# Transformer trunk with gated feed-forward, state-space and attention mixers

A Trainium2 kernel in Tile, and a series of changes to it. Each change is traced through the code, then its result is given.

The kernel keeps six 128-row activation tiles in SBUF and passes them through four gated feed-forward stages and two mixers, with a norm before each. In the feed-forward stages and the projections, each matmul operand is split into a high part and a remainder, and TensorE accumulates three products of the parts in PSUM; the eleven pairs of gate and up weight blocks, and the first ten pairs of down blocks, go through a seven-product block scheme. Weights arrive through a generator that `take` consumes in a fixed order, with `look` pairs prefetched into seven `whl` slots. Large activations share nine `big` slots, and the tile framework derives all waits from the traced reads and writes. In the first mixer, the data of the state-space path is rearranged by way of the DRAM tiles `Ud` and `Yd`.

## The inputs

The reference program's inputs, by name, type and shape:

~~~text
x_prompt: float32 [1, 512, 1024]
x_sample: float32 [1, 256, 1024]
norm_ffn: float32 [2, 2, 1024]
w_ffn_gate: float32 [2, 2, 1024, 2816]
w_ffn_up: float32 [2, 2, 1024, 2816]
w_ffn_down: float32 [2, 2, 2816, 1024]
norm_mix: float32 [2, 1024]
w_in_even: float32 [1, 1024, 2048]
s5_lam_re: float32 [1, 2, 32, 64]
s5_lam_im: float32 [1, 2, 32, 64]
s5_log_dt: float32 [1, 2, 32]
s5_b_re: float32 [1, 2, 32, 64, 16]
s5_b_im: float32 [1, 2, 32, 64, 16]
s5_c_re: float32 [1, 2, 32, 16, 64]
s5_c_im: float32 [1, 2, 32, 16, 64]
s5_d: float32 [1, 512]
s5_w_glu: float32 [1, 512, 512]
s5_b_glu: float32 [1, 512]
na_rpb: float32 [1, 8, 15, 31]
w_out_even: float32 [1, 1024, 1024]
w_in_odd: float32 [1, 1024, 1536]
gqa_sink: float32 [1, 16]
w_out_odd: float32 [1, 1024, 1024]
t5_table: float32 [32, 16]
norm_final: float32 [1024]
~~~

## The kernel

This version passes the check below. Parts that the changes do not touch are left out, as marked.

~~~python
import math
from collections import deque
from contextlib import ExitStack
from itertools import chain
import numpy as np
import concourse.bass as bass
import concourse.tile as tile
from concourse import mybir
from concourse.masks import make_identity
F32 = mybir.dt.float32
F32R = mybir.dt.float32r
I32 = mybir.dt.int32
AF = mybir.ActivationFunctionType
ALU = mybir.AluOpType
PSUM = bass.MemoryType.PSUM
DRAM = bass.MemoryType.DRAM
P = 128
DM = 1024
KM = DM // P
NP, NS = 512, 256
NT = NP + NS
DFF = 2816
NF = DFF // P
EPS = 1e-6
NEG = -1e30
GW = 64
RP, RS = NP // GW, NS // GW
CH = 8
NCH = NT // CH
NCP = NP // CH
G = 32
TILES = [4, 5, 0, 1, 2, 3]
MAGIC = 12582912.0
NA_Q = [(0, 128, 0, 256), (128, 128, 64, 256), (256, 128, 192, 256), (384, 128, 256, 256),
        (512, 128, 512, 160), (640, 128, 608, 160)]
NA_V = [(0, 128), (128, 128), (64, 128), (192, 128), (320, 128), (256, 128), (384, 128),
        (512, 128), (640, 32), (608, 128), (736, 32)]
NA_CH = [(0, 1), (2, 3), (3, 4), (5, 6), (7, 8), (9, 10)]
class Trunk:
    def __init__(self, ctx, tc, a, y_p, y_s):
        self.tc, self.nc, self.a, self.y_p, self.y_s = tc, tc.nc, a, y_p, y_s
        nc = self.nc
        self.cp = ctx.enter_context(tc.tile_pool(name="cp", bufs=1))
        self.xp = ctx.enter_context(tc.tile_pool(name="xp", bufs=1))
        self.wp = ctx.enter_context(tc.tile_pool(name="wp", bufs=1))
        self.pp = ctx.enter_context(tc.tile_pool(name="pp", bufs=8, space=PSUM))
        self.dp = ctx.enter_context(tc.tile_pool(name="dp", bufs=1, space=DRAM))
        self.ident = self.cp.tile([P, P], F32, name="ident")
        make_identity(nc, self.ident)
        warm = self.cp.tile([P, 1], F32, name="one")
# ... lines 51 to 53 left out
        self.x = [self.xp.tile([P, DM], F32, name=f"x{t}", tag=f"x{t}") for t in range(6)]
# ... lines 55 to 57 left out
    def warm(self, after):
        w = self.cp.tile([P, 1], F32, tag="warm", name="warm", bufs=2)
        self.nc.scalar.activation(w, after, AF.Sqrt, bias=self.one, scale=0.0)
    def ps(self):
        return self.pp.tile([P, 512], F32, tag="ps", name="ps")
    def raw(self, src=None):
        r = self.wp.tile([P, 1024], F32, tag="raw", name="raw", bufs=7)
        if src is not None:
            self.nc.sync.dma_start(r, src)
        return r
    def big(self, shape, dt=F32, name="big"):
        return self.wp.tile(shape, dt, tag="big", name=name, bufs=9)
    def split(self, hl, lo, src):
        nc = self.nc
        nc.scalar.copy(hl, src)
        nc.vector.tensor_sub(lo, src, hl.bitcast(F32))
    def part(self, src):
        w = self.wp.tile([P, 2, 512], F32R, tag="whl", name="whl", bufs=7)
        self.split(w[:, 0], w[:, 1], src)
        return w
    def weights(self):
        v = self.nc.vector
        def block(n, *at):
            r = self.raw(self.a[n][at])
            for e in range(2):
                yield (n, *at, e), self.part(r[:, e * 512 : (e + 1) * 512])
        def down(q, b):
            k = lambda z: ("w_down", q, b, z)
            r1, r2 = (self.raw(self.a["w_down"][q, 2 * b + f]) for f in range(2))
            b11, b12, b21, b22 = r1[:, :512], r1[:, 512:], r2[:, :512], r2[:, 512:]
            yield k("11"), self.part(b11)
            t1 = self.wp.tile([P, 512], F32, tag="st", name="st", bufs=2)
            v.tensor_sub(t1, b12, b11)
            v.tensor_sub(b12, b22, b12)
            v.tensor_sub(b11, b22, t1)
            yield k("t2"), self.part(b11)
            yield k("t3"), self.part(b12)
            v.tensor_sub(b12, b21, b11)
            yield k("t4"), self.part(b12)
            yield k("21"), self.part(b21)
            yield k("t1"), self.part(t1)
            yield k("22"), self.part(b22)
        def quad(n, q, b):
            k = lambda z: (n, q, b, z)
            r1 = self.raw(self.a[n][q, 2 * b])
            a11, a12 = r1[:, :512], r1[:, 512:]
            yield k("11"), self.part(a11)
            yield k("12"), self.part(a12)
            r2 = self.raw(self.a[n][q, 2 * b + 1])
            a21, a22 = r2[:, :512], r2[:, 512:]
            s1 = self.wp.tile([P, 512], F32, tag="st", name="st", bufs=2)
            v.tensor_add(s1, a21, a22)
            v.tensor_sub(a21, a11, a21)
            v.tensor_sub(a11, s1, a11)
            yield k("s2"), self.part(a11)
            yield k("s1"), self.part(s1)
            yield k("s3"), self.part(a21)
            v.tensor_sub(a12, a12, a11)
            yield k("s4"), self.part(a12)
            yield k("22"), self.part(a22)
        def fast(q):
            both = ("w_gate", "w_up")
            first, second = ([quad(n, q, b) for n in both] for b in range(2))
            for z in first * 2 + second * 2 + first * 5:
                yield next(z)
            for b in range(1, NF // 2):
                pair = second if b == 1 else [quad(n, q, b) for n in both]
                yield from woven(b, chain(*pair), down(q, b - 1))
            for c in (NF - 2, NF - 1):
                yield from block("w_down", q, c)
        def out(n, kb, half):
            for e in range(2):
                yield from block(n, half, 2 * kb + e)
        yield from fast(0)
        for f in [0, 1, 2, 3] + [4 + e + h for h in range(4) for e in (8, 0, 4)]:
            yield from block("w_in_even", f)
        yield from out("w_out_even", 1, 0)
        for f in range(2):
            yield from block("s5_wg", f)
        for kb, half in ((1, 1), (0, 0), (0, 1)):
            yield from out("w_out_even", kb, half)
        yield from fast(1)
        yield from fast(2)
        for f in (8, 9):
            yield from block("w_in_odd", f)
        for e in range(2):
            yield from block("w_v_odd", e)
        for f in range(8):
            yield from block("w_in_odd", f)
        for kb, half in ((0, 0), (0, 1), (1, 0), (1, 1)):
            yield from out("w_out_odd", kb, half)
        yield from fast(3)
    def fetch(self, n):
        while len(self.queue) < n:
            w = next(self.stream, None)
            if w is None:
                return
            self.queue.append(w)
    def take(self, *key):
        self.fetch(1)
        k, w = self.queue.popleft()
        assert k == key, (k, key)
        self.fetch(self.look)
        return w
    def norm_half(self, t, out):
        ss = self.cp.tile([P, 4], F32, tag="ss", name="ss", bufs=6)
        self.nc.scalar.activation(out[:, 0:512], self.x[t][:, 0:512], AF.Square, accum_out=ss[:, 0:1])
        self.nc.gpsimd.tensor_scalar(ss[:, 1:2], ss[:, 0:1], 1.0 / DM, EPS, ALU.mult, ALU.add)
        return ss
    def norm_rows(self, t, gb, out, ss, parts=1):
        nc = self.nc
        nc.scalar.activation(out[:, 512:1024], self.x[t][:, 512:1024], AF.Square, accum_out=ss[:, 2:3])
        nc.scalar.activation(ss[:, 3:4], ss[:, 2:3], AF.Sqrt, bias=ss[:, 1:2], scale=1.0 / DM)
        nc.vector.reciprocal(ss[:, 0:1], ss[:, 3:4])
        for e in range(parts):
            c = slice(e * DM // parts, (e + 1) * DM // parts)
            nc.vector.scalar_tensor_tensor(out[:, c], self.x[t][:, c], ss[:, 0:1], gb[:, c], ALU.mult, ALU.mult)
    def gain(self, row):
        gb = self.raw()
        self.nc.sync.dma_start(gb, row.partition_broadcast(P))
        return gb
    def gemm(self, o, w, act, k0, n, kk=range(KM), last=KM - 1):
        for k in kk:
            for j, i in ((0, 0), (0, 1), (1, 0)):
                self.nc.tensor.matmul(o, w[k // 4][:, j, k % 4 * P : (k % 4 + 1) * P], act[i][k // 4][:, k % 4, k0 : k0 + n],
                                      start=k == 0 and (j, i) == (0, 0), stop=k == last and (j, i) == (1, 0))
    def ffn(self, q, norm, tail, extra=None):
        nc = self.nc
        v = nc.vector
        B = norm.B
        H = NT // 2
        with ExitStack() as ctx:
            fp = ctx.enter_context(self.tc.tile_pool(name=f"ffn{q}", bufs=1))
            room = self.big([P, 2, 4, H], name="hct")
            h3 = fp.tile([P, 3, 2, H], F32R, tag="h3", name="h3")
            hs = {z: h3[:, i] for i, z in enumerate(("11", "12", "22"))}
            extra = extra(fp, room[:, 1, 2:].rearrange("p a n -> p (a n)")) if extra else iter(())
            def ct():
                return fp.tile([P, H], F32, tag="ct", name="ct", bufs=5)
            def at(f, t):
                return room[:, 0, 2 * f + t]
            def prod(o, w, z, first):
                for k in range(4):
                    for j, i in ((0, 0), (0, 1), (1, 0)):
                        nc.tensor.matmul(o, w[:, j, k * P : (k + 1) * P], B[z][:, i, k], start=first and k == 0 and (j, i) == (0, 0),
                                         stop=k == 3 and (j, i) == (1, 0), skip_group_check=True)
            def quad(n, b, use):
                z = {}
                def get(k):
                    return self.take(n, q, b, k)
                def bank():
                    return self.ps()[:, :H]
                def p1():
                    z["b"] = bank()
                    prod(z["b"], get("11"), "11", True)
                    z["p1"] = room[:, 1, (2 if b == 1 else 0) + (n == "w_up")]
                    nc.scalar.copy(z["p1"], z["b"])
                def p2():
                    o = bank()
                    prod(o, get("12"), "21", True)
                    v.tensor_add(z["p1"], o, z["p1"])
                    if b != 1:
                        use(0, 0, z["p1"])
                def p6():
                    if b == 1:
                        use(0, 0, z["p1"])
                    prod(z["b"], get("s2"), "t2", False)
                    z["u2"] = ct()
                    nc.scalar.copy(z["u2"], z["b"])
                def p5():
                    z["c"] = bank()
                    prod(z["c"], get("s1"), "t1", True)
                    z["r5"] = ct()
                    nc.scalar.copy(z["r5"], z["c"])
                def p7():
                    prod(z["b"], get("s3"), "t3", False)
                    v.tensor_add(z["r5"], z["b"], z["r5"])
                    use(1, 1, z["r5"])
                def p3():
                    prod(z["c"], get("s4"), "22", False)
                    v.tensor_add(z["u2"], z["c"], z["u2"])
                    use(0, 1, z["u2"])
                def p4():
                    prod(z["b"], get("22"), "t4", False)
                    use(1, 0, z["b"])
                return [p1, p2, p6, p5, p7, p3, p4]
            def gate(f, t, o):
                nc.scalar.activation(at(f, t), o, AF.Silu)
            def put(z, src):
                self.split(hs[z][:, 0], hs[z][:, 1], src)
            def up(b):
                last = b == NF // 2 - 1
                sums = {}
                def use(f, t, o):
                    h = at(f, t)
                    v.tensor_mul(h, o, h)
                    if (f, t) != (0, 1):
                        put(f"{t + 1}{f + 1}", h)
                    if (f, t) == ((1, 0) if b == 0 else (0, 1)):
                        h = at(0, 1)
                        if "s1" not in hs:
                            hb = self.big([P, 4, 2, H], F32R, name="hl")
                            hs.update({f"s{i + 1}": hb[:, i] for i in range(4)})
                        if last:
                            hs["21"] = hs["s1"]
                            put("21", h)
                            return
                        sums.update(s1=ct(), s2=ct())
                        v.tensor_add(sums["s1"], h, at(1, 1))
                        v.tensor_sub(h, at(0, 0), h)
                        v.tensor_sub(sums["s2"], sums["s1"], at(0, 0))
                        put("s2", sums["s2"])
                        put("s3", h)
                        put("s1", sums["s1"])
                    if (f, t) == (1, 0) and not last:
                        v.tensor_sub(at(1, 0), at(1, 0), sums["s2"])
                        put("s4", at(1, 0))
                return use
            def down(b):
                z = {}
                def step(h, w, bank, first, i, j):
                    w = self.take("w_down", q, b, w)
                    for n in range(3):
                        if first:
                            z[bank, n] = self.ps()
                        o = z[bank, n]
                        for m, (a, c) in enumerate(((0, 0), (1, 0), (0, 1))):
                            nc.tensor.matmul(o, hs[h][:, c, n * P : (n + 1) * P], w[:, a], start=first and m == 0, stop=m == 2,
                                             skip_group_check=True)
                        xs = self.x[TILES[3 * i + n]][:, j * 512 : (j + 1) * 512]
                        if (i, j) == (1, 0) or (i, j, n) == (0, 0, 0):
                            v.scalar_tensor_tensor(xs, o, 0.5, xs, ALU.mult, ALU.add)
                        else:
                            y = fp.tile([P, 512], F32, tag="y", name="y", bufs=5)
                            nc.scalar.activation(y, o, AF.Copy, scale=0.5)
                            nc.gpsimd.dma_start(xs, y, accum_op=ALU.add)
                return [lambda s=s: step(*s) for s in (
                    ("11", "11", "b", True, 0, 0), ("s2", "t2", "b", False, 0, 1), ("s3", "t3", "b", False, 1, 1),
                    ("22", "t4", "b", False, 1, 0), ("12", "21", "a", True, 0, 0), ("s1", "t1", "c", True, 1, 1),
                    ("s4", "22", "c", False, 0, 1))]
            def pair(b):
                return quad("w_gate", b, gate), quad("w_up", b, up(b))
            g, u = pair(0)
            g1, u1 = pair(1)
            self.look = 4
            rest = norm.rest()
            for s in (norm.turn, g[0], u[0], norm.turn, g[1], u[1], g1[0], u1[0], g1[1], u1[1]):
                s()
            next(rest)
            for z in zip(g[2:], u[2:]):
                if z[0] is not g[2]:
                    next(rest, None)
                for s in z:
                    s()
            for b in range(1, NF // 2):
                g, u = (z[2:] for z in (g1, u1)) if b == 1 else pair(b)
                for s in woven(b, g + u, iter(down(b - 1))):
                    s()
                    if b > 1:
                        next(extra, None)
            for _ in extra:
                pass
            self.warm(at(1, 0)[:, 0:1])
            act = lambda f, i, n: hs[f"{n // 3 + 1}{f + 1}"][:, i, n % 3 * P : (n % 3 + 1) * P]
            for s in self.rows(act, q, tail):
                s()
    def rows(self, act, q, tail):
        nc = self.nc
        st = {}
        def step(n):
# ... lines 328 to 331 left out
            for half in range(2):
                o = self.ps()
                for f, w in enumerate(st["w"]):
                    for j, i in ((0, 0), (1, 0), (0, 1)):
                        nc.tensor.matmul(o, act(f, i, n), w[half][:, j], start=f == 0 and (j, i) == (0, 0), stop=f == 1 and (j, i) == (0, 1))
                xs = self.x[t][:, half * 512 : (half + 1) * 512]
                nc.vector.scalar_tensor_tensor(xs, o, 0.5, xs, ALU.mult, ALU.add)
# ... lines 339 to 341 left out
        return [lambda n=n: step(n) for n in range(6)]
    def out_pass(self, name, kb, half, act, tail=None):
        nc = self.nc
        st = {}
# ... lines 346 to 364 left out
    def fgemm(self, f, hn, evac, norm=None, kk=KM):
        st = {}
        def part(n, k0, m, ks):
            if not st:
                st["w"] = [self.take(*z) for z in f]
            if ks[0] == 0:
                st["o"] = self.ps()[:, 0:m]
            self.gemm(st["o"], st["w"], hn, k0, m, ks, kk - 1)
            if ks[-1] == kk - 1:
                evac(st["o"], k0, m)
            if n == 0 and norm:
                norm.finish()
        h = kk // 2
        return [lambda: part(0, NP, NS, range(kk)), lambda: part(1, 0, NP, range(h)), lambda: part(2, 0, NP, range(h, kk))]
    def s5_matrices(self, pool, spare):
        nc, a = self.nc, self.a
        v = nc.vector
        self.W1d = self.dp.tile([P, G, 2 * P], F32, name="W1d")
        self.W2d = self.dp.tile([P, G, 2 * P], F32, name="W2d")
        self.Ed = self.dp.tile([G, 32, 240], F32, name="Ed")
        self.Md = self.dp.tile([P, G, P], F32, name="Md")
        self.a8d = self.dp.tile([P, 2, 2, 2, 16, 2], F32, name="a8d")
        keep = [self.raw(), pool.tile([P, 480], F32, name="s5k")]
        R = [self.raw(), spare]
        class Room:
            def __init__(self, *tiles):
                self.at = [[t, 0] for t in tiles]
            def __call__(self, shape=(P, G)):
                n = math.prod(shape[1:])
                r = next(r for r in self.at if r[1] + n <= r[0].shape[1])
                z = r[0][: shape[0], r[1] : r[1] + n]
                r[1] += n
                names = " ".join("abcde"[: len(shape) - 1])
                return z.rearrange(f"p ({names}) -> p {names}", **dict(zip("abcde", shape[1:]))) if len(shape) > 2 else z
# ... lines 399 to 512 left out
        def load(q):
            (nc.gpsimd if q > 1 else nc.sync).dma_start(bc[q % 2], a["s5_bc"][q])
# ... lines 515 to 572 left out
        def store(q):
            gs = slice(2 * q, 2 * q + 2)
            nc.gpsimd.dma_start(self.W1d[:, gs, :], w1e.rearrange("p (g n) -> p g n", g=2))
            nc.gpsimd.dma_start(self.Ed[gs].rearrange("g c n -> (g c) n"), ee)
        load(0)
        for q in range(G // 2 + 1):
# ... lines 579 to 583 left out
            if q < G // 2:
                yield from start(q)
        for t_ in range(CH):
            nc.sync.dma_start(self.Md[t_ * 16 : (t_ + 1) * 16],
                              self.Ed[:, 0:16, (7 - t_) * 16 : (7 - t_) * 16 + P].rearrange("g c n -> c g n"))
        yield
    def mixer0(self, norm, tail):
        nc, a = self.nc, self.a
        hn, big = norm.hn, self.big
        Ud = self.dp.tile([CH, G // 8, P, NCH], F32, name="Ud")
        Yd = self.dp.tile([CH, G // 8, P, NCH], F32, name="Yd")
        with ExitStack() as ctx:
            mp = ctx.enter_context(self.tc.tile_pool(name="mix0", bufs=1))
            uT = big([P, 4, CH, NCH], name="uT")
            for f in range(4):
                def evac(o, k0, n, f=f):
                    c0 = k0 // CH
                    nc.scalar.copy(uT[:, f, :, c0 : c0 + n // CH].rearrange("p t n -> p n t"), o.rearrange("p (n t) -> p n t", t=CH))
                weave(self.fgemm(two("w_in_even", f), hn, evac, norm if f == 0 else None))
                nc.sync.dma_start(Ud[:, f].rearrange("t p n -> p t n"), uT[:, f])
            U = big([P, G, NCH], name="U")
            for t in range(CH):
                nc.sync.dma_start(U[t * 16 : (t + 1) * 16], Ud[t].rearrange("i (g c) n -> c (i g) n", c=16))
            qs = {}
            qT, vT = (big([P, 4, NT], name=n) for n in ("qT", "vT"))
            def qkv(h):
                z = {}
                def one(e):
                    def evac(o, k0, n):
                        if e not in z:
                            z[e] = self.raw()[:, :NT] if e else qT[:, h]
                        r = RP if k0 == 0 else RS
                        nc.scalar.activation(z[e][:, k0 : k0 + n].rearrange("p (c r) -> p r c", r=r), o.rearrange("p (r c) -> p r c", r=r),
                                             AF.Copy, scale=GQ if e == 0 else 1.0)
                    return self.fgemm(two("w_in_even", 4 + 4 * e + h), hn, evac)
                def turn():
                    vt = [vT[:, h % 2 * 2 + e].rearrange("p (b n) -> p b n", n=P) for e in range(2)]
                    for e, b in enumerate(range(0, len(NA_V), 3)):
                        pt = self.ps()[:, : 3 * P].rearrange("p (b n) -> p b n", n=P)
                        blk = NA_V[b : b + 3]
                        for c, (k0, nk) in enumerate(blk):
                            nc.tensor.transpose(pt[:nk, c], z[2][:, k0 : k0 + nk], self.ident)
                        o = vt[e // 2][:, e % 2 * 3 : e % 2 * 3 + len(blk)]
                        if all(nk == P for _, nk in blk):
                            nc.scalar.copy(o, pt)
                        else:
                            for c, (_, nk) in enumerate(blk):
                                nc.scalar.copy(o[:nk, c], pt[:nk, c])
                    qs[h] = z[0], z[1], [vt[c // 6][:, c % 6] for c in range(len(NA_V))]
                return one(2) + one(0) + one(1) + [turn]
            def na(h):
                ps, os = {}, {}
                def scores(t):
# ... lines 637 to 641 left out
                    p = mp.tile([P, 2, 256], F32, tag="nap", name="nap", bufs=2)
                    st = mp.tile([P, 2, 16, 2], F32, tag="nast", name="nast", bufs=4).rearrange("p a b c -> p (a b c)")[:, :6]
# ... lines 644 to 655 left out
                def turn(t):
                    p, nk = ps[t], NA_Q[t][3]
                    pt = self.ps().rearrange("p (e j n) -> p e j n", e=2, j=2)
                    pv = mp.tile([P, 2, 2, P], F32, tag="napt", name="napt", bufs=2)
# ... lines 660 to 694 left out
            S = []
# ... lines 696 to 711 left out
            def scan(i):
                n = 2 if i < NCH - NCP - 1 else 1
                at = lambda z, j: z[:, :, :, j : j + (n - 1) * NCP + 1 : NCP]
                t1 = [mp.tile([P, 2, 16, 2], F32, tag="t1" if h else "nast", name="t1", bufs=1 if h else 4)[:, :, :, :n] for h in range(2)]
                t2 = [mp.tile([P, 2, 16, 2], F32, tag=f"t2{h}", name="t2", bufs=1)[:, :, :, :n] for h in range(2)]
                eng = (nc.vector, nc.gpsimd)
                for h in range(2):
                    eng[h].tensor_mul(t1[h], at(S[h], i), a8[:, 0, h, :, :, :n])
                    eng[h].tensor_mul(t2[h], at(S[h][:, ::-1], i), a8[:, 1, h, :, :, :n])
                    eng[h].tensor_add(t1[h], t1[h], at(S[h], i + 1))
                    eng[h].tensor_add(at(S[h], i + 1), t1[h], t2[h])
            mts = {}
            def outputs(b):
                if b % 8 == 0:
                    mts[0] = self.raw(self.Md[:, b : b + 8].rearrange("p g n -> p (g n)"))
                w2 = self.raw(self.W2d[:, b : b + 4].rearrange("p g n -> p (g n)"))
                Sh, gb = S[b // 16], b % 16
                s2 = self.raw()[:, : 8 * NCH].rearrange("p (r g n) -> p r g n", r=2, g=4)
                nc.scalar.copy(s2[0:64], Sh[0:64, :, gb : gb + 4])
                nc.vector.tensor_copy(s2[64:P, :, :, 0:NCP], Sh[64:P, :, gb : gb + 4, NCP - 1 :: -1])
                nc.vector.tensor_copy(s2[64:P, :, :, NCP:NCH], Sh[64:P, :, gb : gb + 4, NCH - 1 : NCP - 1 : -1])
                o = self.ps()[:, 0 : 4 * NCH].rearrange("p (g n) -> p g n", g=4)
                for e in range(4):
                    nc.tensor.matmul(o[:, e], mts[0][:, (b % 8 + e) * P : (b % 8 + e + 1) * P], U[:, b + e], start=True, stop=False)
                    for r in range(2):
                        nc.tensor.matmul(o[:, e], w2[:, e * 256 + r * P : e * 256 + (r + 1) * P], s2[:, r, e], start=False, stop=r == 1)
                nc.scalar.copy(U[:, b : b + 4], o)
            q0 = qkv(0)
            weave(q0[:5])
            weave(q0[5:], [lambda h=h, b=b: inputs(h, b) for h in range(2) for b in range(0, 16, 4)])
            a8 = mp.tile([P, 2, 2, 2, 16, 2], F32, tag="a8", name="a8")
            nc.sync.dma_start(a8, self.a8d)
            scans = [lambda i=i: scan(i) for i in range(NCP - 1)]
            weave(qkv(1), scans[:21], na(0))
            weave(qkv(2), scans[21:42], na(1))
            weave(qkv(3), scans[42:], na(2))
            ob, gl = ([big([P, 4, NT], F32R, name=f"{n}{i}") for i in range(2)] for n in ("ob", "gl"))
            def part(h):
                z = qs[h][0]
                for z0, n, r in ((0, NP, RP), (NP, NS, RS)):
                    src = z[:, z0 : z0 + n].rearrange("p (c r) -> p r c", r=r)
                    hi, lo = (w[:, h, z0 : z0 + n].rearrange("p (r c) -> p r c", r=r) for w in ob)
                    self.split(hi, lo, src)
            cs = [lambda b=b: outputs(b) for b in range(0, G, 4)]
            def send(e):
                for t in range(CH):
                    (nc.sync if e else nc.gpsimd).dma_start(Yd[t, 2 * e : 2 * e + 2].rearrange("i (g c) n -> c (i g) n", c=16),
                                      U[t * 16 : (t + 1) * 16, 16 * e : 16 * e + 16])
            cs.insert(4, lambda: send(0))
            weave(na(3), cs, [lambda h=h: part(h) for h in range(3)])
            part(3)
            send(1)
            yT = big([P, 4, CH, NCH], name="yT")
            g = big([P, 4, NT], name="g")
            for f in range(4):
                nc.sync.dma_start(yT[:, f], Yd[:, f].rearrange("t p n -> p t n"))
                nc.scalar.activation(g[:, f].rearrange("p (n t) -> p n t", t=CH), yT[:, f].rearrange("p t n -> p n t"), AF.Gelu_apprx_tanh)
                self.split(gl[0][:, f], gl[1][:, f], g[:, f])
            bg = mp.tile([P, 4], F32, tag="bg", name="bg")
            nc.sync.dma_start(bg, a["s5_bg"])
            weave(self.out_pass("w_out_even", 1, 0, lambda i, k: ob[i][:, k]))
            yl = [big([P, 4, NT], F32R, name=f"yl{i}") for i in range(2)]
            def gate(f):
                ya = {}
                def evac(o, k0, n):
                    if not ya:
                        ya[0] = self.raw()[:, :NT]
                    sg = ya[0][:, k0 : k0 + n]
                    nc.scalar.activation(sg, o, AF.Sigmoid, bias=bg[:, f : f + 1])
                    nc.vector.tensor_mul(sg, sg, g[:, f, k0 : k0 + n])
                    self.split(yl[0][:, f, k0 : k0 + n], yl[1][:, f, k0 : k0 + n], sg)
                return self.fgemm([("s5_wg", f // 2, f % 2)], [[z] for z in gl], evac, None, 4)
            self.look = 3
            for f in range(4):
                weave(gate(f))
# ... lines 787 to 789 left out
    def mixer1(self, norm, tail):
        nc, a = self.nc, self.a
        hn = norm.hn
        with ExitStack() as ctx:
            mp = ctx.enter_context(self.tc.tile_pool(name="mix1", bufs=1))
            sk = mp.tile([P, 2, 16], F32, name="sk", tag="sk")
# ... lines 796 to 798 left out
            V = mp.tile([P, 6, 256], F32, name="V", tag="V")
            halves = slice(0, 64), slice(64, P)
            second = [mp.tile([P, 2, 4, P], F32R, tag=f"ql{i}", name="ql") for i in range(2)]
# ... lines 802 to 805 left out
            def block(f, out, scale):
                def evac(o, k0, n):
                    nc.scalar.activation(out[:, k0 : k0 + n], o, AF.Copy, scale=scale)
                return self.fgemm(two("w_in_odd", f), hn, evac)
# ... lines 810 to 814 left out
            def biases(m):
                z = self.big([P, 8, 384], name="gb")
                nc.sync.dma_start(z, a["gqa_bias"][m])
                return z
            def keys(m):
                def evac(o, k0, n):
                    for e in range(2):
                        r, x = halves[e], halves[1 - e]
                        z = kk[:, 2 * m + e, k0 : k0 + n]
                        nc.scalar.copy(z[r], o[r])
                        nc.vector.tensor_sub(z[x], o[r], z[r].bitcast(F32))
                return self.fgemm(two("w_in_odd", 8 + m), hn, evac, norm if m == 0 else None)
            def att(m, store):
                bias, pend, pts, qq = [] if m else [bias0], {}, [], {}
                def queries(t):
                    q = qT[m][:, :, t * P : (t + 1) * P]
                    hh = self.wp.tile([P, 2, 512], F32R, tag="whl", name="whl", bufs=7).rearrange("p e (h n) -> p e h n", h=4)
                    lo = second[len(qq) % 2]
                    for e, r in enumerate(halves):
                        nc.scalar.copy(hh[r, e], q[r])
                        nc.vector.tensor_sub(lo[r, e], q[r], hh[r, e].bitcast(F32))
                        if e:
                            nc.scalar.copy(hh[halves[0], 1], q[r])
                        else:
                            nc.gpsimd.tensor_copy(hh[halves[1], 0], hh[r, 0].bitcast(F32))
                    qq[t] = hh, lo
                def scores(u):
# ... lines 842 to 850 left out
                    st = mp.tile([P, 20], F32, tag="st", name="st", bufs=4)
# ... lines 852 to 916 left out
            def keep(t, o):
                nc.scalar.copy(qT[0][:, :, t * P : (t + 1) * P], o)
# ... lines 919 to 922 left out
            def store(t, o):
                self.split(*(w[:, :, t * P : (t + 1) * P] for w in ob[1]), o)
# ... lines 925 to 929 left out
    def run(self, upto=99):
        nc, a = self.nc, self.a
        rows = [("norm_ffn", 0), ("norm_mix", 0), ("norm_ffn", 1), ("norm_ffn", 2), ("norm_mix", 1), ("norm_ffn", 3)][:upto]
        def load(t):
            src = a["x_prompt"][t * P : (t + 1) * P, :] if t < 4 else a["x_sample"][(t - 4) * P : (t - 3) * P, :]
            nc.sync.dma_start(self.x[t], src)
        fast = (0, 2, 3, 5)
        def make(k):
            if k == len(rows):
                return NormOut(self, a["norm_final"][0])
            return (NormS if k in fast else NormT)(self, a[rows[k][0]][rows[k][1]])
# ... lines 941 to 949 left out
        def tail(k):
            def first_use():
                self.norm = make(k)
                return self.norm
            return first_use
        stages = [lambda n, t: self.ffn(0, n, t, self.s5_matrices), self.mixer0, lambda n, t: self.ffn(1, n, t),
                  lambda n, t: self.ffn(2, n, t), self.mixer1, lambda n, t: self.ffn(3, n, t)]
        for k, s in enumerate(stages[:upto]):
            s(self.norm, tail(k + 1))
def weave(main, *sides):
    done = [0] * len(sides)
    for i, m in enumerate(main):
        m()
        for k, s in enumerate(sides):
            while done[k] < round((i + 1) * len(s) / len(main)):
                s[done[k]]()
                done[k] += 1
def woven(b, main, side):
    at = (1, 2, 4, 5, 7, 8, 9) if b == 1 else (1, 3, 5, 7, 9, 11, 13)
    for i, m in enumerate(main, 1):
        yield m
        if i in at:
            yield next(side)
def two(n, f):
    return [(n, f, e) for e in range(2)]
class NormOut:
    def __init__(self, k, row):
        self.k, self.gb = k, k.gain(row)
    def before(self, t):
        self.o = self.k.raw()
        self.ss = self.k.norm_half(t, self.o)
    def after(self, t):
        k, o = self.k, self.o
        k.norm_rows(t, self.gb, o, self.ss, 2)
        dst = k.y_p[t * P : (t + 1) * P, :] if t < 4 else k.y_s[(t - 4) * P : (t - 3) * P, :]
        for e in range(2):
            c = slice(e * 512, (e + 1) * 512)
            k.nc.sync.dma_start(dst[:, c], o[:, c])
class NormT:
    late = 2
    def __init__(self, k, row):
        self.k, self.gb = k, k.gain(row)
        self.pend = []
        self.room()
    def room(self):
        self.k.look = 2
        self.hn = [[self.k.big([P, 4, NT], F32R, name=f"hn{i}{h}") for h in range(2)] for i in range(2)]
    def before(self, t):
        self.xs = self.k.raw()
        self.ss = self.k.norm_half(t, self.xs)
    def after(self, t):
        self.k.norm_rows(t, self.gb, self.xs, self.ss)
        self.pend.append((t, self.xs))
        if len(self.pend) > self.late:
            self.turn()
    def turn(self):
        k = self.k
        t, xs = self.pend.pop(0)
        pts = [k.ps() for _ in range(2)]
        for b in range(2):
            for c in range(4):
                k.nc.tensor.transpose(pts[b][:, c * P : (c + 1) * P], xs[:, (4 * b + c) * P : (4 * b + c + 1) * P], k.ident)
        self.keep(t, *(z.rearrange("p (c n) -> p c n", c=4) for z in pts))
    def keep(self, t, *pts):
        for b in range(2):
            self.k.split(*(h[b][:, :, t * P : (t + 1) * P] for h in self.hn), pts[b])
    def finish(self):
        while self.pend:
            self.turn()
        self.k.look = 3
class NormS(NormT):
    def room(self):
        self.k.look = 2
        self.C = []
    def new(self, *zz):
        for z in zz:
            self.B[z] = self.k.big([P, 2, 4, NT // 2], F32R, name=f"b{z}")
    def hi(self, z, n, src):
        self.k.nc.scalar.copy(self.B[z][:, 0, :, n * P : (n + 1) * P], src)
    def lo(self, z, n, src):
        h, o = (self.B[z][:, i, :, n * P : (n + 1) * P] for i in range(2))
        self.k.nc.vector.tensor_sub(o, src, h.bitcast(F32))
    def keep(self, t, b1, b2):
        k, v = self.k, self.k.nc.vector
        copy = k.nc.scalar.copy
        n = TILES.index(t)
        if n == 0:
            self.B = {}
            self.new("11", "21")
            self.S = [k.big([P, 6, 4, P], name="S1")]
        s1 = self.S[0]
        if n < 3:
            for z, s, b in (("11", s1[:, n], b1), ("21", s1[:, 3 + n], b2)):
                self.hi(z, n, b)
                copy(s, b)
                self.lo(z, n, b)
            return
        n -= 3
        if n == 0:
            self.new("t1", "t2")
            self.S.append(k.big([P, 6, 4, P], name="S2"))
        if n % 2 == 0:
            self.c = k.raw().rearrange("p (h c n) -> p h c n", h=2, c=4)
        s2 = self.S[1]
        self.C.append(self.c[:, n % 2])
        v.tensor_sub(s1[:, n], b1, s1[:, n])
        v.tensor_sub(s2[:, n], b2, s1[:, n])
        copy(s2[:, 3 + n], b1)
        copy(self.C[n], b2)
        self.hi("t2", n, s2[:, n])
        self.hi("t1", n, s1[:, n])
    def rest(self):
        v = self.k.nc.vector
        s1, s2 = self.S
        for n in range(3):
            v.tensor_sub(s1[:, 3 + n], s1[:, 3 + n], s2[:, n])
            self.lo("t2", n, s2[:, n])
        yield
        for n in range(3):
            self.lo("t1", n, s1[:, n])
        yield
        def part(z, src):
            self.new(z)
            for n in range(3):
                self.hi(z, n, src(n))
                self.lo(z, n, src(n))
        for n in range(3):
            v.tensor_sub(s2[:, 3 + n], self.C[n], s2[:, 3 + n])
        part("t3", lambda n: s2[:, 3 + n])
        yield
        part("22", lambda n: self.C[n])
        yield
        part("t4", lambda n: s1[:, 3 + n])
        yield
GQ = 0.125
def _t5_bucket(rel):
    half, exact = 16, 8
    n = np.abs(rel)
    nf = np.maximum(n, 1).astype(np.float32)
    large = exact + (np.log(nf / np.float32(exact)) / np.float32(math.log(128 / exact)) * np.float32(half - exact)).astype(np.int32)
    large = np.minimum(large, half - 1)
    return np.where(rel > 0, half, 0) + np.where(n < exact, n, large)
def _na_index(t):
    q0, nq, k0, nk = NA_Q[t]
    r, b = (RP, 0) if t < 4 else (RS, NP)
    qi, ki = np.arange(q0 - b, q0 - b + nq)[:, None], np.arange(k0 - b, k0 - b + nk)[None, :]
    qc, qr, kc, kr = qi // r, qi % r, ki // r, ki % r
    c0 = np.clip(qc - 8, 0, GW - 16)
    ok = (kc >= c0) & (kc < c0 + 16)
    return np.where(ok, (kr - qr + 7) * 31 + (kc - qc + 15), 15 * 31)
def _layout(i):
# ... lines 1101 to 1126 left out
    o["s5_eye"] = c(np.tile(np.concatenate([np.eye(16, dtype=f), np.zeros((16, 16), f)]), (2, 1)))
# ... lines 1128 to 1139 left out
def kernel(**inputs):
# ... lines 1141 to 1144 left out
    aps = {k: nc.dram_tensor(f"in_{k}", z.shape, mybir.dt.from_np(z.dtype), kind="ExternalInput").ap() for k, z in arrays.items()}
    y_p = nc.dram_tensor("y_p", (NP, DM), F32, kind="ExternalOutput").ap()
    y_s = nc.dram_tensor("y_s", (NS, DM), F32, kind="ExternalOutput").ap()
# ... lines 1148 to 1153 left out
~~~

## The check

Each version is built for the chip and then run in the instruction-level simulator with its race detector on. The run must end, and the outputs must be finite and agree with the reference within bounds. A version can fail by a data race (a PSUM bank conflict among them), a semaphore race, a deadlock, NaN or inf, wrong values, a read of memory that it has not written, or a refusal by the build. The simulator fills memory that was never written with NaN and refuses most reads of bytes that still belong to an earlier tile. Tile gives a tile its slot at its first write; tiles of one tag take their slots in the order in which the code first writes them, while other ready work may be reordered; a deadlock over slots is found when the kernel is built.

## Change 1, to the kernel above

~~~diff
--- before.py
+++ after.py
@@ -122,7 +122,7 @@
                 yield next(z)
             for b in range(1, NF // 2):
                 pair = second if b == 1 else [quad(n, q, b) for n in both]
-                yield from woven(b, chain(*pair), down(q, b - 1))
+                yield from woven(chain(*pair), 10 if b == 1 else 14, down(q, b - 1), 7)
             for c in (NF - 2, NF - 1):
                 yield from block("w_down", q, c)
         def out(n, kb, half):
@@ -216,11 +216,8 @@
                     o = bank()
                     prod(o, get("12"), "21", True)
                     v.tensor_add(z["p1"], o, z["p1"])
-                    if b != 1:
-                        use(0, 0, z["p1"])
+                    use(0, 0, z["p1"])
                 def p6():
-                    if b == 1:
-                        use(0, 0, z["p1"])
                     prod(z["b"], get("s2"), "t2", False)
                     z["u2"] = ct()
                     nc.scalar.copy(z["u2"], z["b"])
@@ -253,8 +250,7 @@
                     v.tensor_mul(h, o, h)
                     if (f, t) != (0, 1):
                         put(f"{t + 1}{f + 1}", h)
-                    if (f, t) == ((1, 0) if b == 0 else (0, 1)):
-                        h = at(0, 1)
+                    if (f, t) == (0, 1):
                         if "s1" not in hs:
                             hb = self.big([P, 4, 2, H], F32R, name="hl")
                             hs.update({f"s{i + 1}": hb[:, i] for i in range(4)})
@@ -270,8 +266,8 @@
                         put("s3", h)
                         put("s1", sums["s1"])
                     if (f, t) == (1, 0) and not last:
-                        v.tensor_sub(at(1, 0), at(1, 0), sums["s2"])
-                        put("s4", at(1, 0))
+                        v.tensor_sub(h, h, sums["s2"])
+                        put("s4", h)
                 return use
             def down(b):
                 z = {}
@@ -311,7 +307,7 @@
                     s()
             for b in range(1, NF // 2):
                 g, u = (z[2:] for z in (g1, u1)) if b == 1 else pair(b)
-                for s in woven(b, g + u, iter(down(b - 1))):
+                for s in woven(iter(g + u), len(g + u), iter(down(b - 1)), 7):
                     s()
                     if b > 1:
                         next(extra, None)
@@ -964,12 +960,13 @@
             while done[k] < round((i + 1) * len(s) / len(main)):
                 s[done[k]]()
                 done[k] += 1
-def woven(b, main, side):
-    at = (1, 2, 4, 5, 7, 8, 9) if b == 1 else (1, 3, 5, 7, 9, 11, 13)
-    for i, m in enumerate(main, 1):
-        yield m
-        if i in at:
+def woven(main, n, side, m):
+    done = 0
+    for i in range(n):
+        yield next(main)
+        while done < round((i + 1) * m / n):
             yield next(side)
+            done += 1
 def two(n, f):
     return [(n, f, e) for e in range(2)]
 class NormOut:
~~~

The change spaces the `down` steps evenly in `woven`, calls `use(0, 0, z["p1"])` in `p2` for every block, and builds `s1` to `s3` at `(0, 1)` in block 0 too. Two things are to be checked: whether `hl`, `t4` and `S1` can share the `big` slots in their first-write order, and whether every `hs` entry and `at` slice is last read before the next block overwrites it.

In block 0 the fourth stage of `rest` writes `22` before `p3`, and the fifth writes `t4` before `p4`. `use` now reaches `hb = self.big([P, 4, 2, H], F32R, name="hl")` at `(0, 1)`, in `p3`, so `hl` is first written before `t4`. Nine slots have gone to `11`, `21`, `S1`, `S2`, `t1`, `t2`, `hct`, `t3` and `22`. `S2` is last read for `t3`, and `hl` takes its slot.

`t4` then needs `S1`'s slot, yet `S1` is freed only after `part("t4", lambda n: s1[:, 3 + n])` has copied it into `t4`. The other eight tiles are used up to block 10, whose weights pass through seven `whl` slots behind the pair that block 0's `p4` holds; `p4` reads `t4`. The circle is closed.

At the second place, `g1[1]` and `u1[1]` overwrite `at(0, 0)` and `hs["11"]` before block 0's sums and `down(0)` read them, and the last `down` step reads `s4` after `p4` rewrote it. Those spoil values at run time; the slot deadlock stops the build first.

Verdict: it deadlocks.

Result: the version deadlocked.

~~~text
DeadlockException: Deadlock detected!
Tile bt4_614 (needed by I-615, InstTensorCopy from kernel.py::1025) is waiting for a slot of tag 'big' of pool 'wp' (bufs=9); all of that tag's slots are held by S1_143, b11_141, b21_142, b22_551, bt1_216, bt2_217, bt3_508, hct_229, hl_602.
Tile whl_913 (needed by I-914, InstTensorCopy from kernel.py::72) is waiting for a slot of tag 'whl' (without tag= or offset=, a tile's tag is its name) of pool 'wp' (bufs=7); all of that tag's slots are held by whl_515, whl_532, whl_720, whl_803, whl_834, whl_870, whl_892.
Tile st_1303 (needed by I-1304, InstTensorTensor from kernel.py::109) is waiting for a slot of tag 'st' (without tag= or offset=, a tile's tag is its name) of pool 'wp' (bufs=2); all of that tag's slots are held by st_1018, st_992.
[cut]
~~~

## Change 2, to the kernel above

~~~diff
--- before.py
+++ after.py
@@ -172,8 +172,19 @@
         for e in range(parts):
             c = slice(e * DM // parts, (e + 1) * DM // parts)
             nc.vector.scalar_tensor_tensor(out[:, c], self.x[t][:, c], ss[:, 0:1], gb[:, c], ALU.mult, ALU.mult)
-    def gain(self, row):
+    def gain(self, row, spread=False):
         gb = self.raw()
+        if spread:
+            nc = self.nc
+            one, r = (self.raw()[0:1] for _ in range(2))
+            nc.vector.memset(one[:, :P], 1.0)
+            nc.sync.dma_start(r, row)
+            for e in range(2):
+                c = slice(e * 512, (e + 1) * 512)
+                o = self.ps()
+                nc.tensor.matmul(o, one[:, :P], r[:, c], start=True, stop=True)
+                nc.scalar.copy(gb[:, c], o)
+            return gb
         self.nc.sync.dma_start(gb, row.partition_broadcast(P))
         return gb
     def gemm(self, o, w, act, k0, n, kk=range(KM), last=KM - 1):
@@ -192,6 +203,7 @@
             h3 = fp.tile([P, 3, 2, H], F32R, tag="h3", name="h3")
             hs = {z: h3[:, i] for i, z in enumerate(("11", "12", "22"))}
             extra = extra(fp, room[:, 1, 2:].rearrange("p a n -> p (a n)")) if extra else iter(())
+            act = lambda f, i, n: hs[f"{n // 3 + 1}{f + 1}"][:, i, n % 3 * P : (n % 3 + 1) * P]
             def ct():
                 return fp.tile([P, H], F32, tag="ct", name="ct", bufs=5)
             def at(f, t):
@@ -216,7 +228,7 @@
                     o = bank()
                     prod(o, get("12"), "21", True)
                     v.tensor_add(z["p1"], o, z["p1"])
-                    if b != 1:
+                    if b > 1:
                         use(0, 0, z["p1"])
                 def p6():
                     if b == 1:
~~~

The change gives `gain` an optional `spread` path that broadcasts by matmul, adds an earlier `act` definition in `ffn`, and turns the test `b != 1` in `p2` into `b > 1`. Two things are to be checked: whether `gain` still returns `row` on every partition of `gb` at each call, and whether `at(0, 0)` and `hs["11"]` are written for each block before they are read.

`gain` gets `spread=False` as a default, and the diff alters no call: `NormOut` and `NormT` still use `k.gain(row)`. The branch under `if spread:` is never entered, and `row.partition_broadcast(P)` fills all 128 partitions of `gb` by the same DMA. The earlier `act` is a lambda that nothing calls before the same expression is bound again ahead of `self.rows`. This place holds.

`use(0, 0, z["p1"])` is now called in `p2` when `b > 1` and in `p6` when `b == 1`. For `b == 0` neither test is true, so neither `gate` nor `up` writes `at(0, 0)`, which is `room[:, 0, 0]` of the tile `hct`. The first write to that slice is block 1's gate `p6`, after all of block 0.

Block 0's last step, `p4` of `w_up`, calls `use(1, 0, ...)`, which builds the sums there and runs `v.tensor_sub(h, at(0, 0), h)`. That reads a slice of `hct` that has not been written yet. `hs["11"]` is missing for the same reason, but `down(0)` reads it only in the following loop, so `hct` is met first.

Verdict: it reads memory that it has not written, or goes out of bounds.

Result: the version read memory that it had not written, or went out of bounds.

~~~text
RuntimeError: Attempt to read data for sbuf tensor hct_229 (id: 40) accessed memory that's uninitialized
~~~

## Change 3, to the kernel above

~~~diff
--- before.py
+++ after.py
@@ -1019,7 +1019,7 @@
         self.k.look = 3
 class NormS(NormT):
     def room(self):
-        self.k.look = 2
+        self.k.look = 3
         self.C = []
     def new(self, *zz):
         for z in zz:
@@ -1062,11 +1062,10 @@
         v = self.k.nc.vector
         s1, s2 = self.S
         for n in range(3):
-            v.tensor_sub(s1[:, 3 + n], s1[:, 3 + n], s2[:, n])
+            self.lo("t1", n, s1[:, n])
+        yield
+        for n in range(3):
             self.lo("t2", n, s2[:, n])
-        yield
-        for n in range(3):
-            self.lo("t1", n, s1[:, n])
         yield
         def part(z, src):
             self.new(z)
@@ -1079,6 +1078,8 @@
         yield
         part("22", lambda n: self.C[n])
         yield
+        for n in range(3):
+            v.tensor_sub(s1[:, 3 + n], s1[:, 3 + n], s2[:, n])
         part("t4", lambda n: s1[:, 3 + n])
         yield
 GQ = 0.125
~~~

The change sets `look` to 3 in `NormS.room`, and in `rest` writes the low part of `t1` before that of `t2` and moves the `s1[:, 3 + n]` subtraction next to `t4`. Two things are to be checked: whether `t4` can obtain a `big` slot with `S2` read until that subtraction, and whether both halves of `t2` and `t1` are written before `p6` and `p5` read them.

Before `t4` is first written, the nine `big` slots hold `11`, `21`, `S1`, `S2`, `t1`, `t2`, `hct`, `t3` and `22`. The moved `v.tensor_sub(s1[:, 3 + n], s1[:, 3 + n], s2[:, n])` is the last reader of `S2`; it stands before `part("t4", ...)` and needs nothing from `t4`. The slices `s2[:, n]` are intact, since only `s2[:, 3 + n]` is overwritten for `t3`. `S2` is released and `t4` takes its slot. `hl` follows in `p4` and takes `S1`'s. This place holds.

Of these two, `keep` writes only the high halves, by `self.hi("t2", ...)` and `self.hi("t1", ...)`; the low halves come from `rest`. `ffn` calls `next(rest)` once before the loop, and `if z[0] is not g[2]` skips the call for `p6`. So exactly one stage has run when `p6` starts, and that stage now writes the low half of `t1`.

`prod(z["b"], get("s2"), "t2", False)` takes `(j, i)` as `(0, 0)`, then `(0, 1)`. Its second matmul reads `B["t2"][:, 1, 0]`, which is written only by the next stage, before `p5`. The read comes before any write of those bytes.

Verdict: it reads memory that it has not written, or goes out of bounds.

Result: the version read memory that it had not written, or went out of bounds.

~~~text
RuntimeError: Attempt to read data for sbuf tensor bt2_217 (id: 37) accessed memory that's uninitialized
~~~

## Change 4, to the kernel above

~~~diff
--- before.py
+++ after.py
@@ -122,7 +122,7 @@
                 yield next(z)
             for b in range(1, NF // 2):
                 pair = second if b == 1 else [quad(n, q, b) for n in both]
-                yield from woven(b, chain(*pair), down(q, b - 1))
+                yield from woven(chain(*pair), 10 if b == 1 else 14, down(q, b - 1), 7)
             for c in (NF - 2, NF - 1):
                 yield from block("w_down", q, c)
         def out(n, kb, half):
@@ -253,8 +253,7 @@
                     v.tensor_mul(h, o, h)
                     if (f, t) != (0, 1):
                         put(f"{t + 1}{f + 1}", h)
-                    if (f, t) == ((1, 0) if b == 0 else (0, 1)):
-                        h = at(0, 1)
+                    if (f, t) == (0, 1):
                         if "s1" not in hs:
                             hb = self.big([P, 4, 2, H], F32R, name="hl")
                             hs.update({f"s{i + 1}": hb[:, i] for i in range(4)})
@@ -270,8 +269,8 @@
                         put("s3", h)
                         put("s1", sums["s1"])
                     if (f, t) == (1, 0) and not last:
-                        v.tensor_sub(at(1, 0), at(1, 0), sums["s2"])
-                        put("s4", at(1, 0))
+                        v.tensor_sub(h, h, sums["s2"])
+                        put("s4", h)
                 return use
             def down(b):
                 z = {}
@@ -311,7 +310,7 @@
                     s()
             for b in range(1, NF // 2):
                 g, u = (z[2:] for z in (g1, u1)) if b == 1 else pair(b)
-                for s in woven(b, g + u, iter(down(b - 1))):
+                for s in woven(iter(g + u), len(g + u), iter(down(b - 1)), 7):
                     s()
                     if b > 1:
                         next(extra, None)
@@ -964,12 +963,13 @@
             while done[k] < round((i + 1) * len(s) / len(main)):
                 s[done[k]]()
                 done[k] += 1
-def woven(b, main, side):
-    at = (1, 2, 4, 5, 7, 8, 9) if b == 1 else (1, 3, 5, 7, 9, 11, 13)
-    for i, m in enumerate(main, 1):
-        yield m
-        if i in at:
+def woven(main, n, side, m):
+    done = 0
+    for i in range(n):
+        yield next(main)
+        while done < round((i + 1) * m / n):
             yield next(side)
+            done += 1
 def two(n, f):
     return [(n, f, e) for e in range(2)]
 class NormOut:
~~~

The change spaces the `down` steps evenly through `woven` by a count, and makes `use` build `s1` to `s3` at `(0, 1)` in block 0 as in later blocks. Two things are to be checked: whether `down(b - 1)` reads each `hs` entry, `s4` included, before block `b` rewrites it, and whether `hl` and `t4` each get a `big` slot in their first-write order while `S1` is held.

For block 1, `round((i + 1) * 7 / 10)` places the seven `down(0)` steps after main steps 1, 3, 4, 5, 7, 8 and 10. They read `11`, `s2`, `s3`, `22`, `12`, `s1`, `s4`. Block 1 rewrites `11` at step 6, `22` at 8, `s1` to `s3` at 9, and `12` and `s4` at 10. Six reads come in time. The seventh follows `p4` of `w_up`, which has already put the new `s4`; with 14 main steps the last one lands after 14, again that `p4`. Blocks 1 to 9 thus feed `down` a wrong `s4`.

That needs a run, and the slots fail at the build. `hl` is now written in block 0's `p3`, before the last stage of `rest` writes `t4`. With `11`, `21`, `S1`, `S2`, `t1`, `t2`, `hct`, `t3` and `22` in the nine slots, `hl` takes the one that `S2` frees after `t3`. `t4` must wait for `S1`, whose last readers are the writes of `t4` itself. The other tiles are needed by later blocks, whose weights queue in `whl` behind the pair that `p4` holds until `t4` exists. This is a deadlock.

Verdict: it deadlocks.

Result: the version deadlocked.

~~~text
DeadlockException: Deadlock detected!
Tile bt4_610 (needed by I-611, InstTensorCopy from kernel.py::1028) is waiting for a slot of tag 'big' of pool 'wp' (bufs=9); all of that tag's slots are held by S1_143, b11_141, b21_142, b22_547, bt1_216, bt2_217, bt3_504, hct_229, hl_598.
Tile whl_913 (needed by I-914, InstTensorCopy from kernel.py::72) is waiting for a slot of tag 'whl' (without tag= or offset=, a tile's tag is its name) of pool 'wp' (bufs=7); all of that tag's slots are held by whl_511, whl_528, whl_717, whl_800, whl_834, whl_870, whl_892.
Tile st_1303 (needed by I-1304, InstTensorTensor from kernel.py::109) is waiting for a slot of tag 'st' (without tag= or offset=, a tile's tag is its name) of pool 'wp' (bufs=2); all of that tag's slots are held by st_1018, st_992.
[cut]
~~~
